# A change to a kernel

A Trainium2 kernel in raw Bass. Each change is traced through the code before it is run; then its result is given, and at the end why.

## The inputs

From the reference program:

~~~python
D_MODEL = 1024
BATCH = 1
SEQ = 256
DEPTH = 1
DEC_BATCH = 8
DEC_SEQ = 8
PAST_LEN = 1024
PAGE_SIZE = 128
HEAD_DIM = 64
N_HEADS = D_MODEL // HEAD_DIM
A_HEADS = N_HEADS // 2
B_HEADS = N_HEADS - A_HEADS
B_KV_HEADS = 2
B_GROUP = B_HEADS // B_KV_HEADS
A_PATTERNS = ((128, 1), (512, 4), (2048, 16))
A_BUF_MAX = 2048
CMP_LEN = 32
CMP_STRIDE = 16
CMP_HID = 256
SEL_BLOCK = 64
SEL_TOPN = 16
WIN = 512
BAND_BLOCK = 128
SEL_QBLOCK = 16
ROPE_THETA = 500000.0
ROT_DIM = HEAD_DIM // 4
ATTN_SCALE = HEAD_DIM ** -0.5
PEER_HEADS = 8
PEER_KEYS = 128
PEER_EXPERTS = PEER_KEYS * PEER_KEYS
PEER_DK = 256
PEER_TOPK = 16
PEER_CHUNK = 256
LN_EPS = 1e-5
DN_ALPHA = (2 * DEPTH) ** 0.25
DN_BETA = (8 * DEPTH) ** -0.25
PROJ_SIZES = (A_HEADS * HEAD_DIM,) * 3 + (B_HEADS * HEAD_DIM,) + (B_KV_HEADS * HEAD_DIM,) * 6 + (3 * B_HEADS,)
PROJ_DIM = sum(PROJ_SIZES)
kernel_name = 'hymba_longnet_nsa_peer'
~~~

The reference program's inputs, by name, type and shape:

~~~text
x_prompt: float32 [1, 256, 1024]
x_sample: float32 [8, 8, 1024]
cache_a_k: float32 [1, 8, 1024, 8, 64]
cache_a_v: float32 [1, 8, 1024, 8, 64]
cache_cmp_k: float32 [1, 80, 128, 2, 64]
cache_cmp_v: float32 [1, 80, 128, 2, 64]
cache_sel_k: float32 [1, 80, 128, 2, 64]
cache_sel_v: float32 [1, 80, 128, 2, 64]
cache_win_k: float32 [1, 8, 512, 2, 64]
cache_win_v: float32 [1, 8, 512, 2, 64]
page_table: int32 [8, 8]
w_in: float32 [1, 1024, 2840]
w_o: float32 [1, 1024, 1024]
cmp_pe_k: float32 [1, 32, 64]
cmp_w1_k: float32 [1, 2048, 256]
cmp_w2_k: float32 [1, 256, 64]
cmp_pe_v: float32 [1, 32, 64]
cmp_w1_v: float32 [1, 2048, 256]
cmp_w2_v: float32 [1, 256, 64]
ln1_g: float32 [1, 1024]
ln1_b: float32 [1, 1024]
ln2_g: float32 [1, 1024]
ln2_b: float32 [1, 1024]
peer_wq: float32 [1, 1024, 2048]
peer_k1: float32 [1, 8, 128, 128]
peer_k2: float32 [1, 8, 128, 128]
peer_u: float32 [1, 16384, 1024]
peer_v: float32 [1, 16384, 1024]
~~~

## The kernel

This version passes the check below. Parts that the changes do not touch are left out, as marked.

~~~python
from contextlib import ExitStack
import numpy as np
import concourse.bass as bass
from concourse import mybir
F32 = mybir.dt.float32
F32R = mybir.dt.float32r
BF16 = mybir.dt.bfloat16
I32 = mybir.dt.int32
U32 = mybir.dt.uint32
ALU = mybir.AluOpType
ACT = mybir.ActivationFunctionType
AX = mybir.AxisListType
class Names:
    pass
P = 128
# ... lines 16 to 19 left out
NT = 8
# ... lines 21 to 23 left out
PAST = 1024
HD = 64
HEADS = 8
KVH = 2
G = HEADS // KVH
SCALE = HD ** -0.5
NEG = -1e30
ROT = HD // 4
# ... lines 32 to 35 left out
HK_VA, HK_KC, HK_VC, HK_VS, HK_VW, HK_GL, HK_W = 0, 512, 640, 768, 896, 1024, 1048
HR_QB, HR_QR, HR_QA, HR_KA, HR_KS, HR_W = 0, 512, 1024, 1536, 2048, 2304
ROPED = (HR_W - HR_QR) // HD
WCOLS = [512, 512, 512, 280, 512, 512]
WOFF = [KD * c for c in np.cumsum([0] + WCOLS).tolist()]
QB0, QR0, QA0, KA0, KS0, KW0, NTT = 0, 4, 8, 12, 16, 17, 18
PAGES = PAST // P
CMP_W1 = 16
NC_S = 63
NC_P = 15
NC_ALL = 64 + NC_P
PE_BLOCK = 80
NG_ALL = 8 * (PAGES + 3)
C0_W = P + 2 * TILES * HALF
BIG_LOW = 2 * KVH * 16 * HD
BIG_RT = BIG_LOW + 512
BIG_W2 = BIG_RT + 4 * ROPED * HALF
BIG_PE = BIG_W2 + 2 * 2 * HD
BIG_END = BIG_PE + 2 * CMP_W1
def project_block(nc, d, t, s):
    with ExitStack() as ctx:
        sb = lambda n, sh, dt=F32: ctx.enter_context(nc.sbuf_tensor(n, sh, dt))
        xT = t.big[:, 0:KD * ROWS].rearrange("p (k n) -> p k n", k=KD)
        xh, xl = sb("x_hi", [P, KD, HWC], F32R), sb("x_lo", [P, KD, SEQ], F32R)
        w = [x[:, 1024 * y:1024 * (y + 1)] for x in (t.ca, t.big[:, BIG_END:BIG_END + 2048]) for y in range(2)][0:3]
        wh, wl = sb("w_in_hi", [P, 2, 2 * 512], F32R), sb("w_in_lo", [P, 2, 2 * 512], F32R)
        low = t.big[0:64, BIG_LOW:BIG_LOW + 512]
        hr2 = t.mid[:, 0:2 * HR_W].rearrange("p (i n) -> p i n", i=2)
        hr = [hr2[:, 0], hr2[:, 1], t.OT[:].rearrange("p k n -> p (k n)")[:, 0:HR_W]]
        idle = sb("idle_columns", [P, 512], BF16)
        rt = t.big[:, BIG_RT:BIG_W2].rearrange("p (x g n) -> p x g n", x=4, g=ROPED)
        ps = [t.psum[:, i] for i in range(6)]
        pt = [t.psum[:, 6 + i].rearrange("p (c n) -> p c n", n=P) for i in range(2)]
        block = ctx.enter_context(nc.Block())
        hk, TT, c0 = t.hk, t.TT, t.c0
        def places(n, i):
            r = RT[i]
            if n == 3:
                return [(hr[i][0:r, HR_KS:HR_W], 0, 256), (hk[0:r, i, HK_GL:HK_W], 256, 280)]
            dst = hr[i][0:r, 512 * (n + (n > 0)):512 * (n + (n > 0)) + 512] if n < 3 else hk[0:r, i, 512 * (5 - n):512 * (6 - n)]
            return [(dst, 0, 512)]
        ident = c0[:, 0:P]
        nblk = len(WCOLS)
        steps = [(n, x) for n in range(nblk) for x in range(4)]
        rows_turned = [t.psum[:, a, 0:SEQ] for a in range(2)]
        @block.sync
        def _(sp):
            for u, (n, x) in enumerate(steps):
                c = 2 * WCOLS[n]
                if n == 0:
                    sp.dma_start(xT[:, 2 * x:2 * x + 2], d.xT[:, 2 * x:2 * x + 2]).then_inc(s[f"x_in{x}"], 16)
                if u >= 3:
                    sp.wait_ge(s["w_lo"], u - 2)
                sp.dma_start(w[u % 3][:, 0:c], d.w_in[:, WOFF[n] + x * c:WOFF[n] + (x + 1) * c]).then_inc(s[f"w_in{u % 3}"], 16)
                if (n, x) == (1, 0):
                    sp.dma_start(c0[:], d.c0).then_inc(s["c0"], 16)
                    sp.dma_start(t.pe, d.pe).then_inc(s["c0"], 16)
                    sp.dma_start(t.ptab[:], d.page_table).then_inc(s["ptab"], 16)
                if (n, x) == (2, 0):
                    sp.dma_start(t.w1k, d.w1k).then_inc(s["w1"], 16)
                if (n, x) == (3, 0):
                    sp.dma_start(t.w1v, d.w1v).then_inc(s["w1"], 16)
            sp.wait_ge(s["evac"], 3 * (nblk - 1))
            for i in range(TILES):
                sp.dma_start(d.o_kv[P * i:P * i + RT[i], :], hk[0:RT[i], i, 512:1024]).then_inc(s["out_kv"], 16)
            for i in range(TILES):
                r, o = RT[i], P * i
                sp.wait_ge(s["roped"], i + 1)
                sp.dma_start(d.o_ak[o:o + r, :], hr[i][0:r, HR_KA:HR_KS]).then_inc(s["out0"], 16)
                sp.dma_start(d.o_ksw[o:o + r, :], hr[i][0:r, HR_KS:HR_W]).then_inc(s["out0"], 16)
            sp.wait_ge(s["evac"], 3 * nblk)
            for i in range(TILES):
                sp.dma_start(d.o_av[P * i:P * i + RT[i], :], hk[0:RT[i], i, 0:512]).then_inc(s["out0"], 16)
            sp.wait_ge(s["out_kv"], 48)
            sp.wait_ge(s["out0"], 16 * 9)
        @block.tensor
        def _(pe):
            def turn(i):
                pe.wait_ge(s["c0"], 32)
                pe.wait_ge(s["roped"], i + 1)
# ... lines 116 to 121 stand in the diff
                                          ident[0:RT[i], 0:RT[i]])
                    mm.then_inc(s["turned"], 1)
            def turn_prompt(a):
                for i in range(2):
                    mm = pe.transpose(rows_turned[a][:, P * i:P * i + P], hk[:, i, HK_KC + P * a:HK_KC + P * a + P], ident)
                mm.then_inc(s["cmp_turn"], 1)
            pe.wait_ge(s["cmp_rp"], 1)
            for x in range(16):
                pe.matmul(t.psum[:, 7], idle[:, 0:P], idle[:], start=True, stop=True)
            for u, (n, x) in enumerate(steps):
                pe.wait_ge(s["w_lo"], u + 1)
                c = WCOLS[n]
                for i in range(TILES):
                    if n >= 2 and x == 0:
                        pe.wait_ge(s["evac"], 3 * (n - 2) + i + 1)
                    out = ps[3 * (n % 2) + i]
                    for k in range(2):
                        for y, (a, b) in enumerate(((xh, wh), (xh, wl), (xl, wh))[0:3 if i < 2 else 2]):
                            mm = pe.matmul(out[:, 0:c], a[:, 2 * x + k, P * i:P * i + P], b[:, u % 2, k * c:(k + 1) * c],
                                           start=(x + k + y == 0), stop=(x == 3 and k == 1 and y == (2 if i < 2 else 1)))
                    if x == 3 and i < 2:
                        mm.then_inc(s["proj"], 1)
                mm.then_inc(s["w_used"], 1)
            pe.wait_ge(s["c0"], 32)
            pe.wait_ge(s["evac"], 3 * (nblk - 1))
            for a in range(2):
                turn_prompt(a)
            for i in range(TILES):
                turn(i)
        @block.scalar
        def _(act):
            def evac(n):
                if n:
                    act.wait_ge(s["evac"], 3 * n)
                for i in range(TILES):
                    if i < 2:
                        act.wait_ge(s["proj"], 2 * n + i + 1)
                    else:
                        act.wait_ge(s["w_used"], 4 * (n + 1))
                    if i == 2:
                        c = WCOLS[n]
                        act.activation(low[:, 0:c], ps[3 * (n % 2) + 2][64:P, 0:c], ACT.Copy).then_inc(s["h_low"], 1)
                        continue
                    src = ps[3 * (n % 2) + i]
                    for dst, a, b in places(n, i):
                        ins = act.activation(dst, src[:, a:b], ACT.Copy)
                    ins.then_inc(s["evac"], 1)
            for u, (n, x) in enumerate(steps):
                c = 2 * WCOLS[n]
                if n == 0:
                    k = slice(2 * x, 2 * x + 2)
                    act.wait_ge(s[f"x_in{x}"], 16)
                    act.activation(xh[:, k, 0:ROWS], xT[:, k], ACT.Copy)
                act.wait_ge(s[f"w_in{u % 3}"], 16 * (u // 3 + 1))
                if u >= 2:
                    act.wait_ge(s["w_used"], u - 1)
                act.activation(wh[:, u % 2, 0:c], w[u % 3][:, 0:c], ACT.Copy).then_inc(s["w_hi"], 1)
                if n and x == 1:
                    evac(n - 1)
                if u >= 8:
                    if u == 8:
                        act.wait_ge(s["ptab"], 16)
                    load_cmp_pages(act, t, d, s, (u - 8) // PAGES, 0, [u - 8])
            evac(nblk - 1)
            act.wait_ge(s["evac"], 12)
            act.activation(t.gates[:, 0:2, :], hk[:, 0:2, HK_GL:HK_W], ACT.Exp, scale=-1.0).then_inc(s["gate_e"], 1)
            act.activation(t.gates[0:RT[2], 2, :], hk[0:RT[2], 2, HK_GL:HK_W], ACT.Exp, scale=-1.0).then_inc(s["gate_e"], 1)
            def own_pages(a):
                act.wait_ge(s["cmp_turn"], a + 1)
                for k in range(KVH):
                    for x in range(2):
                        src = rows_turned[a][k * HD:(k + 1) * HD].rearrange("p (w g r x) -> p x w r g", w=2, g=8, x=2)[:, x]
                        ins = act.activation(t.cpg[x * HD:(x + 1) * HD, 0, PAGES:PAGES + 2, a, k], src, ACT.Copy)
                ins.then_inc(s["cmp_rp"], 1)
            for i in range(TILES):
                for g in range(5):
                    u, n = 5 * i + g, 4 if g < 4 else 2
                    if u % 2:
                        act.wait_ge(s["turned"], u + 1)
                        act.activation(TT[:, 4 * g:4 * g + n, P * i:P * i + RT[i]], pt[u % 2][:, 0:n, 0:RT[i]], ACT.Copy).then_inc(s["turned_act"], 1)
# ... lines 202 to 204 left out
        def _(ve):
# ... lines 206 to 225 left out
            def evac_last(n):
                ve.wait_ge(s["h_low"], n + 1)
                ve.wait_ge(s["evac"], 3 * n + 2)
                for dst, a, b in places(n, 2):
                    ins = ve.scalar_tensor_tensor(dst, ps[3 * (n % 2) + 2][0:64, a:b], 1.0, low[:, a:b], ALU.mult, ALU.add)
                ins.then_inc(s["evac"], 1)
            def turn_rope(i):
# ... lines 233 to 236 left out
                z = hr[i][0:r, HR_QR:HR_W].rearrange("p (g d) -> p g d", d=HD)
# ... lines 238 to 262 left out
            for g in range(2):
                for k in range(KVH):
# ... lines 265 to 267 left out
        def _(gp):
            gp.memset(idle[:], 0.0)
            gp.memset(t.cpg[:, 0, PAGES + 2], 0.0).then_inc(s["cmp_rp"], 1)
KEEPS = 10 * NB
def keep_copy(gp, d, s, c):
    b, x = c // 10, c % 10
    r = slice(32 * (x % 4), 32 * (x % 4 + 1))
    if x < 4:
        dst, src = d.keep_ak[b, r], d.a_k[b, r, :, NT:PAST]
    elif x < 8:
        r = slice(r.start, min(r.stop, P - 1))
        dst, src = d.keep_av[b, r], d.a_v[b, r.start + 1:r.stop + 1]
    elif x == 8:
        dst, src = d.keep_wk[b], d.w_k[b, :, NT:512]
    else:
        dst, src = d.keep_wv[b], d.w_v[b, 2:P]
    gp.dma_start(dst, src).then_inc(s["kept"], 16)
# ... lines 285 to 317 left out
def compress_block(nc, d, t, s):
    with ExitStack() as ctx:
        sb = lambda n, sh, dt=F32: ctx.enter_context(nc.sbuf_tensor(n, sh, dt))
        hid = sb("cmp_hidden", [P, 2, 2, KVH, NC_ALL])
# ... lines 322 to 328 left out
        pc = sb("smp_cmp", [64, NB, NC_S])
# ... lines 330 to 335 left out
        bank = lambda i: t.psum[:, i]
        ph = [bank(h)[:, 0:2 * (NG_ALL + 1)].rearrange("p (k n) -> p k n", k=KVH) for h in range(2)]
        po = bank(2)
        block = ctx.enter_context(nc.Block())
        pages, w1, w2 = t.cpg, [t.w1k, t.w1v], [t.w2k, t.w2v]
        hk, TT, OT, ident, ca = t.hk, t.TT, t.OT, t.c0[:, 0:P], t.ca
        units = [(b, a) for b in range(NB - 2) for a in range(2)] + [(b, a) for a in range(2) for b in (NB - 2, NB - 1)]
        blocks = lambda b: NC_S if b else NC_ALL
        NK = len(units) - 2
# ... lines 345 to 353 left out
        def _(sp):
            sp.dma_start(t.w2k, d.w2k).then_inc(s["w2"], 16)
            sp.dma_start(t.w2v, d.w2v).then_inc(s["w2"], 16)
            sp.dma_start(t.ca[:], d.ca).then_inc(s["ca"], 16)
            sp.wait_ge(s["gate"], 2)
            sp.dma_start(d.gate_rows, t.gates[0:RT[2], 2, :]).then_inc(s["out0"], 16)
            sp.wait_ge(s["out0"], 16 * 10)
            for br in range(3):
                rows = d.gate_rows.rearrange("(b t) (r h) -> r h t b", t=NT, r=3)[br]
                for h in range(HEADS):
                    sp.dma_start(t.gs[h * NT:(h + 1) * NT, :, br], rows[h], allow_slow_non_contiguous=True).then_inc(s["gs"], 16)
            for b in range(2, NB):
                sp.wait_ge(s["cmp_hid"], 4 * (b - 1))
                load_cmp_pages(sp, t, d, s, b % 2, b * PAGES)
                if b in (3, 5):
                    x = (b - 3) // 2
                    sp.dma_start(t.big[:, 4 * PAST * x:4 * PAST * (x + 1)].rearrange("p (c n) -> p c n", c=4), d.a_k[x]).then_inc(s[f"ld_ka{x}"], 16)
                if b == 4:
                    for x in range(2):
                        sp.dma_start(t.kw[:, x], d.w_k[x]).then_inc(s[f"ld_ka{x}"], 16)
            for x in range(2):
                load_sel_pages(sp, t, d, s, x)
            sp.wait_ge(s["cmp_hid"], 2 * NK)
            sp.dma_start(t.va[:, 0].rearrange("p j n -> p (j n)"), d.a_v[0]).then_inc(s["ld_v0"], 16)
            sp.wait_ge(s["p_pv"], NU)
            for x in range(2):
                sp.dma_start(t.vw[:, x].rearrange("p j n -> p (j n)"), d.w_v[x]).then_inc(s[f"ld_v{x}"], 16)
            sp.wait_ge(s["p_scores"], NU)
            load_sel_pages(sp, t, d, s, 2)
            sp.wait_ge(s["cmp_hid"], 2 * len(units))
            sp.dma_start(t.va[:, 1].rearrange("p j n -> p (j n)"), d.a_v[1]).then_inc(s["ld_v1"], 16)
        @block.gpsimd
        def _(gp):
            gp.memset(qd[:], 0.0).then_inc(s["diag_zero"], 1)
            gp.memset(qa, 0.0).then_inc(s["diag_zero"], 1)
            gp.memset(qn, 0.0).then_inc(s["diag_zero"], 1)
            gp.memset(pen, 0.0).then_inc(s["diag_zero"], 1)
            gp.wait_ge(s["diag_zero"], 4)
            def q_diag(x):
                i, c, k = PUNITS[last_reader(x)]
                q = {"A": QA0, "cmp": QB0, "win": QR0}[k] + c
                if x >= 4:
                    gp.wait_ge(s["p_scores"], last_reader(x - 4) + 1)
                for e in range(2):
                    h = slice(e * HD, (e + 1) * HD)
                    ins = gp.tensor_copy(qd[h, x % 4, e, :], TT[h, q, P * i:P * i + P])
                ins.then_inc(s["p_q"], 1)
            for x in range(4):
                q_diag(x)
            for u in range(len(units)):
                if u:
                    gp.wait_ge(s["cmp_hid"], 2 * u)
                for x in range(4):
                    keep_copy(gp, d, s, 16 + 4 * u + x)
                for h in range(2):
                    for v in prompt_steps(u, h):
                        for x in range(4, 3 * NU // 4):
                            if last_reader(x - 4) == v:
                                q_diag(x)
        @block.tensor
        def _(pe):
            pe.wait_ge(s["w1"], 32)
            def hidden(u, h, part=range(CMP_W1)):
                b, a = units[u]
                if h == 0:
                    pe.wait_ge(s[f"cmp_pg{b % 2}"], 16 * PAGES * (b // 2 + 1))
                if u and part[0] == 0:
                    pe.wait_ge(s["cmp_gelu"], 2 * (u - 1) + h + 1)
                pages_n = PAGES if b else PAGES + 3
                n = 8 * pages_n
                for c in part:
                    rhs = pages[:, b % 2, 0:pages_n, a, :, c % 8, :].rearrange("p g k b -> p k g b")
                    o = ph[h][:, :, 1:1 + n] if c < 8 else ph[h][:, :, 0:n]
                    mm = pe.matmul(o.rearrange("p k (g b) -> p k g b", b=8), w1[a][:, c, h * P:(h + 1) * P], rhs,
                                   start=(c == 0), stop=(c == CMP_W1 - 1), skip_group_check=True)
                if part[-1] == CMP_W1 - 1:
                    mm.then_inc(s["cmp_hid"], 1)
            def second(u):
                b, a = units[u]
                n = blocks(b)
                if u == 0:
# ... lines 435 to 447 stand in the diff
                                               start=(h == 0), stop=(h == 1))
                mm.then_inc(s["cmp_second"], 1)
            def p_scores(u):
                i, c, k = PUNITS[u]
                n = prompt_shape(u)[0]
                if u >= 2:
                    pe.wait_ge(s["p_masked"], u - 1)
                pe.wait_ge(s["p_q"], prompt_queries(u) + 1)
                keys = {"A": TT[:, KA0 + c, 0:n], "cmp": t.kc[:, NB, 0:min(n, NC_P)], "sel": TT[:, KS0, 0:n], "win": TT[:, KW0, 0:n]}[k]
                for e in range(2):
                    mm = pe.matmul(bank(3 + u % 2)[:, 256 * e:256 * e + n], qd[:, prompt_queries(u) % 4, e, :], keys, start=True, stop=True)
                mm.then_inc(s["p_scores"], 1)
            def p_turn(u):
                n, nk, kr = prompt_shape(u)
                pe.wait_ge(s["p_weighed"], u + 1)
                if u >= 2:
                    pe.wait_ge(s["p_turned_out"], u - 1)
                for e in range(2):
                    for x in range(nk):
                        mm = pe.transpose(bank(5 + u % 2)[0:kr, (2 * e + x) * P:(2 * e + x + 1) * P], pp[:, u % 4, e, x * P:x * P + kr], ident)
                mm.then_inc(s["p_turned"], 1)
            def p_pv(u):
                i, c, k = PUNITS[u]
                n, nk, kr = prompt_shape(u)
                pe.wait_ge(s["p_turned_out"], u + 1)
                g = u // 4
                if k == "cmp" or g and k == "A":
                    pe.wait_ge(s["p_OT"], 2 * g + (k == "cmp"))
                for x in range(nk):
                    for e in range(2):
                        v = {"A": hk[:, x, (2 * c + e) * HD:(2 * c + e + 1) * HD], "cmp": t.vc[0:min(kr, NC_P), NB, e * HD:(e + 1) * HD],
                             "sel": hk[:, x, HK_VS + e * HD:HK_VS + (e + 1) * HD],
                             "win": hk[:, x, HK_VW + e * HD:HK_VW + (e + 1) * HD]}[k]
                        mm = pe.matmul(bank(7)[e * HD:(e + 1) * HD, 0:P], v, pT[0:kr, u % 2, 2 * e + x, :],
                                       start=(x == 0 and k in ("A", "cmp")), stop=(x == nk - 1 and k in ("A", "win")), skip_group_check=True)
                mm.then_inc(s["p_pv"], 1)
            def prompt(u, h):
                for v in prompt_steps(u, h):
                    if v == 0:
                        pe.wait_ge(s["cmp_done"], 1)
                    if v == 4:
                        pe.wait_ge(s["cmp_done"], 2)
                    if v < NU:
                        p_scores(v)
                    if 3 <= v < NU + 3:
                        p_turn(v - 3)
                    if v >= 4:
                        p_pv(v - 4)
            def block_scores():
                pe.wait_ge(s["diag"], 12)
                pe.wait_ge(s["cmp_done"], NK)
                pe.wait_ge(s["p_OT"], NU // 2)
                for b in range(NB):
                    mm = pe.matmul(bank(3)[0:64, b * NC_S:(b + 1) * NC_S], qn[:, 0, b, :], t.kc[:, b, :], start=True, stop=True)
                mm.then_inc(s["i_mm"], 1)
            def block_turn():
                pe.wait_ge(s["i_pc"], 4)
                for b in range(NB):
                    mm = pe.transpose(bank(5)[0:NC_S, b * 64:(b + 1) * 64], pc[:, b, :], ident[0:64, 0:64])
                mm.then_inc(s["i_mm"], 1)
            def block_sums():
                pe.wait_ge(s["i_pc"], 5)
                for b in range(NB):
                    mm = pe.matmul(bank(4)[0:64, b * NSEL:(b + 1) * NSEL], pcT[:, b, :], ca[0:NC_S, CA_OV:CA_OV + NSEL], start=True, stop=True)
                mm.then_inc(s["i_mm"], 1)
            def head_sums():
                pe.wait_ge(s["i_pc"], 6)
                pe.matmul(bank(6)[0:64, 0:NB * NSEL], ca[0:64, CA_GS:CA_GS + 64], x1[:], start=True, stop=True).then_inc(s["i_mm"], 1)
            for u in range(len(units)):
                hidden(u, 0)
                if u == NK:
                    second(u - 1)
                    block_scores()
                if u == NK + 1:
                    block_turn()
                prompt(u, 0)
                if u == NK + 1:
                    hidden(u, 1, range(CMP_W1 // 2))
                    block_sums()
                    hidden(u, 1, range(CMP_W1 // 2, 3 * CMP_W1 // 4))
                    head_sums()
                    hidden(u, 1, range(3 * CMP_W1 // 4, CMP_W1))
                    second(u - 1)
                else:
                    hidden(u, 1)
                    if 1 <= u < NK:
                        second(u - 1)
                prompt(u, 1)
            second(len(units) - 1)
        @block.scalar
        def _(act):
            def p_exp(u):
                n = prompt_shape(u)[0]
                act.wait_ge(s["p_max"], u + 1)
                for e in range(2):
                    v = pp[:, u % 4, e, 0:n]
                    ins = act.activation(v, v, ACT.Exp, bias=nm[:, 2 * u + e:2 * u + e + 1], accum_out=sm[:, 2 * u + e:2 * u + e + 1])
                ins.then_inc(s["p_exp"], 1)
            def p_out(u):
                n, nk, kr = prompt_shape(u)
                act.wait_ge(s["p_turned"], u + 1)
                if u >= 2:
                    act.wait_ge(s["p_pv"], u - 1)
                src = bank(5 + u % 2)[0:kr, :].rearrange("p (e x q) -> p e x q", e=2, x=2)[:, :, 0:nk, :]
                dst = pT[0:kr, u % 2].rearrange("p (e x) q -> p e x q", e=2)[:, :, 0:nk, :]
                act.activation(dst, src, ACT.Copy).then_inc(s["p_turned_out"], 1)
            def p_OT(u):
                i, c, k = PUNITS[u]
                act.wait_ge(s["p_pv"], u + 1)
                act.activation(OT[:, c + (0 if k == "A" else 4), P * i:P * i + P], bank(7)[:, 0:P], ACT.Copy).then_inc(s["p_OT"], 1)
            def gelu(u, h):
                b, a = units[u]
                n = blocks(b)
                act.wait_ge(s["cmp_hid"], 2 * u + h + 1)
                if b == 0:
                    act.wait_ge(s["cmp_bias"], 2 * a + h + 1)
                if u >= 2:
                    act.wait_ge(s["cmp_second"], u - 1)
                act.activation(hid[:, u % 2, h, :, 0:n], ph[h][:, :, 1:1 + n], ACT.Gelu_apprx_tanh,
                               bias=bias[:, a, h:h + 1]).then_inc(s["cmp_gelu"], 1)
            def prompt(u, h):
                for v in prompt_steps(u, h):
                    if 3 <= v < NU + 3:
                        p_out(v - 3)
                    if v >= 4 and PUNITS[v - 4][2] in ("A", "win"):
                        p_OT(v - 4)
                    if v < NU:
                        p_exp(v)
            for u in range(len(units)):
                gelu(u, 0)
                if u == NK + 1:
                    act.wait_ge(s["i_mm"], 2)
                    act.activation(pcT.rearrange("p b r -> p (b r)"), bank(5)[0:NC_S, :], ACT.Copy).then_inc(s["i_pc"], 1)
                prompt(u, 0)
                if u == NK:
                    act.wait_ge(s["i_pc"], 2)
                    act.activation(pc[:], pc[:], ACT.Exp).then_inc(s["i_pc"], 1)
                gelu(u, 1)
# ... lines 586 to 592 stand in the diff
                ve.wait_ge(s["diag_zero"], 4)
                for c in range(4):
                    for e in range(2):
                        h = slice(e * HD, (e + 1) * HD)
                        n = e * NT
                        ve.tensor_copy(qa[h, :, c, n:n + NT], TT[h, QA0 + c, SEQ:ROWS].rearrange("p (b t) -> p b t", t=NT)).then_inc(s["diag"], 1)
                for x, q0 in enumerate((QB0, QR0)):
                    for e in range(2):
                        h = slice(e * HD, (e + 1) * HD)
                        ve.tensor_copy(qn[h, x, :, e * 32:(e + 1) * 32].rearrange("p b (g t) -> p b g t", t=NT),
                                       TT[h, q0:q0 + G, SEQ:ROWS].rearrange("p g (b t) -> p b g t", t=NT)).then_inc(s["diag"], 1)
            def p_mask(u):
                i, c, k = PUNITS[u]
                n = prompt_shape(u)[0]
                ve.wait_ge(s["p_scores"], u + 1)
                if u >= 4:
                    ve.wait_ge(s["p_turned"], u - 3)
                base, w = {"A": (CA_PA, P), "cmp": (CA_PB, NC_P)}.get(k, (CA_PC, P))
                mask = ca[:, base + w * i:base + w * i + n].unsqueeze(1).broadcast_to([P, 2, n])
                v = pp[:, u % 4, :, 0:n]
                ve.scalar_tensor_tensor(v, bank(3 + u % 2).rearrange("p (e n) -> p e n", e=2)[:, :, 0:n], SCALE, mask, ALU.mult, ALU.add)\
                  .then_inc(s["p_masked"], 1)
                ve.wait_ge(s["p_masked"], u + 1)
                z = nm[:, 2 * u:2 * u + 2]
                if k != "cmp":
                    ve.tensor_reduce(z, v, AX.X, ALU.max, negate=True).then_inc(s["p_max"], 1)
                else:
                    j = (u // 4) + 1
                    ve.tensor_reduce(z, v, AX.X, ALU.max, negate=True).then_inc(s["p_cmax"], 1)
                    ve.wait_ge(s["p_cmax"], j)
                    ve.tensor_scalar(z, z, -NEG * 0.1, None, ALU.min).then_inc(s["p_max"], 1)
            def p_weigh(u):
                i, c, k = PUNITS[u]
                n = prompt_shape(u)[0]
                ve.wait_ge(s["p_exp"], u + 1)
                zs, z = sm[:, 2 * u:2 * u + 2], rs[:, 2 * u:2 * u + 2]
                if k == "cmp":
                    ve.tensor_scalar(zs, zs, TINY, None, ALU.max).then_inc(s["p_csum"], 1)
                    ve.wait_ge(s["p_csum"], u // 4 + 1)
                ve.reciprocal(z, zs).then_inc(s["p_rec"], 1)
                if k != "A":
                    br = KINDS.index(k) - 1
                    gate = t.gates[:, i, br * HEADS:(br + 1) * HEADS].rearrange("p (k g) -> p k g", k=KVH)[:, :, c]
                    ve.wait_ge(s["p_rec"], u + 1)
                    ve.tensor_tensor(z, z, gate, ALU.mult).then_inc(s["p_fac"], 1)
                    ve.wait_ge(s["p_fac"], u - u // 4)
                else:
                    ve.wait_ge(s["p_rec"], u + 1)
                for e in range(2):
                    v = pp[:, u % 4, e, 0:n]
                    ins = ve.tensor_scalar(v, v, rs[:, 2 * u + e:2 * u + e + 1], None, ALU.mult)
                ins.then_inc(s["p_weighed"], 1)
            def compressed(u):
                b, a = units[u]
                ve.wait_ge(s["cmp_second"], u + 1)
                if a == 0:
                    if b == 0:
                        ve.tensor_copy(t.kc[:, NB, 0:NC_P], po[:, 64:NC_ALL])
                    ve.tensor_copy(t.kc[:, b, :], po[:, 0:NC_S]).then_inc(s["cmp_done"], 1)
                else:
                    if b == 0:
                        ve.tensor_copy(t.vc[0:NC_P, NB, :], po[0:NC_P, P:2 * P])
                    ve.tensor_copy(t.vc[:, b, :], po[0:NC_S, 0:P]).then_inc(s["cmp_done"], 1)
            def prompt(u, h):
                for v in prompt_steps(u, h):
                    if v < NU:
                        p_mask(v)
                    if 1 <= v <= NU:
                        p_weigh(v - 1)
            def gates():
                ve.wait_ge(s["gate_e"], 2)
                g2 = [t.gates[:, 0:2, :], t.gates[0:RT[2], 2, :]]
                for a in g2:
                    ve.tensor_scalar(a, a, 1.0, None, ALU.add).then_inc(s["gate_a"], 1)
                ve.wait_ge(s["gate_a"], 2)
                for a in g2:
                    ve.reciprocal(a, a).then_inc(s["gate"], 1)
            over = lambda z: z.unsqueeze(2).broadcast_to([64, NB, NC_S])
            def block_weights():
                ve.wait_ge(s["i_mm"], 1)
                ve.tensor_scalar(pc[:].rearrange("p b n -> p (b n)"), bank(3)[0:64, 0:NB * NC_S], SCALE, None, ALU.mult).then_inc(s["i_dve"], 1)
# ... lines 674 to 705 left out
            for u in range(len(units)):
# ... lines 707 to 724 left out
def attention_block(nc, d, t, s, front):
    with ExitStack() as ctx:
# ... lines 727 to 747 left out
        bank = lambda i: t.psum[:, i]
# ... lines 749 to 786 left out
        def _(pe):
# ... lines 788 to 813 left out
            def turn(b, n):
# ... lines 815 to 824 left out
                elif n == 2:
# ... lines 826 to 834 left out
            def values(b):
# ... lines 836 to 842 left out
                for j in range(8):
# ... lines 844 to 850 left out
                    if j == 5:
                        pe.matmul(cmp, pcT[:, b, :], t.vc[:, b, :], start=True, stop=True)
# ... lines 853 to 886 left out
        def _(act):
            def s_exp(b, n):
# ... lines 889 to 891 left out
                elif n == 1:
# ... lines 893 to 896 left out
            def s_out(b, n):
# ... lines 898 to 902 left out
                if n < 2:
                    ins = act.activation(zA[:, q, 4 * n:4 * n + 4, :].rearrange("p j r -> p (j r)"), o, ACT.Copy)
                elif n == 2:
                    ins = act.activation(zB[:, q, 0:8, :].rearrange("p j r -> p (j r)"), o, ACT.Copy)
                else:
                    act.activation(zB[:, q, 8:12, :].rearrange("p j r -> p (j r)"), o[:, 0:256], ACT.Copy)
                    act.activation(zB[0:NT, q, 12:14, :].rearrange("p j r -> p (j r)"), o[0:NT, 256:384], ACT.Copy)
                    ins = act.activation(zAn[:, q, :], o[0:NT, 384:512], ACT.Copy)
                ins.then_inc(s["s_turned_out"], 1)
            def s_OT(b):
# ... lines 913 to 915 left out
                for e in range(2):
                    h = slice(e * HD, (e + 1) * HD)
                    act.activation(OT[h, 0:4, r], o[h, 0:P].rearrange("p (c q) -> p c q", c=4)[:, :, e * NT:(e + 1) * NT], ACT.Copy)
                    ins = act.activation(OT[h, 4:8, r], o[h, P:P + 64].rearrange("p (k g q) -> p k g q", k=KVH, g=G)[:, e], ACT.Copy)
# ... lines 920 to 995 left out
        self.s, self.first, self.order, self.x, self.psum, self.y, self.lnp, self.bn, self.mv = s, first, order, x, psum, y, lnp, bn, mv
# ... lines 997 to 1061 left out
        mm = pe.matmul(t.psum[:, 5 + 2 * (n % 2), 0:SEQ], u[:, k * P:(k + 1) * P], t.xT[:, k, 0:SEQ], start=(k == 0), stop=(k == KD - 1))
    mm.then_inc(s["hp_mm"], 1)
def early_out(act, d, t, s, n):
# ... lines 1065 to 1068 left out
    act.activation(t.hp[:, m], t.psum[:, 5 + 2 * m, 0:SEQ], ACT.Copy).then_inc(s["hp_out"], 1)
# ... lines 1070 to 1072 left out
def route_block(nc, d, t, s):
    with ExitStack() as ctx:
# ... lines 1075 to 1108 left out
        bank = lambda i: t.psum[:, i]
# ... lines 1110 to 1114 left out
        units = [x for g in by_group for x in g]
        head = lambda u: 8 * units[u][0] + 2 * units[u][1]
# ... lines 1117 to 1143 left out
        def _(pe):
# ... lines 1145 to 1181 left out
            for g in range(4):
# ... lines 1183 to 1187 left out
                for i, l in by_group[g]:
                    u = units.index((i, l))
# ... lines 1190 to 1202 left out
            pe.wait_ge(s["id_sum"], len(units))
# ... lines 1204 to 1212 left out
        def _(act):
            for i in range(TILES):
                norm.root(act, i)
                norm.scale(act, i)
                for x in range(2 * i, 2 * i + 2):
                    c = 4 * (x % 2)
                    act.wait_ge(s["x_turn"], x + 1)
                    act.activation(xT[:, c:c + 4, P * i:P * i + RT[i]], bank(6 + x % 2).rearrange("p (c q) -> p c q", q=P)[:, :, 0:RT[i]],
                                   ACT.Copy).then_inc(s["x_out"], 1)
            act.wait_ge(s["x_out"], 6)
            for g in range(4):
                for j in range(4 * g, 4 * g + 4):
                    act.wait_ge(s["q_mm"], j + 1)
                    act.activation(qT[:, j, :], bank(j % 2)[:, 0:ROWS], ACT.Copy).then_inc(s["q_out"], 1)
                for x in by_group[g]:
                    u = units.index(x)
# ... lines 1229 to 1231 left out
                    act.activation(sc[:, u % 3], bank(2 + u % 2).rearrange("p (j n) -> p j n", n=P), ACT.Copy).then_inc(s["sc_out"], 1)
                    if u in after_unit:
                        early_out(act, d, t, s, after_unit[u])
                if g == 0:
                    act.activation(t.x1h[:], xT[:, :, 0:SEQ], ACT.Copy).then_inc(s["x_hi"], 1)
# ... lines 1237 to 1243 left out
        def _(gp):
# ... lines 1245 to 1248 left out
            for u in range(len(units)):
# ... lines 1250 to 1282 left out
        def _(ve):
# ... lines 1284 to 1294 left out
            def top16(n, base, src, src2, vals, idxs, names):
                a, b, c = names
                for j in range(n):
                    ve.max(vals(j)[:, 0:8], src(j)).then_inc(s[a], 1)
                ve.wait_ge(s[a], base + n)
                for j in range(n):
                    ve.max_index(idxs(j)[:, 0:8], vals(j)[:, 0:8], src(j))
                    ve.match_replace(src2(j), vals(j)[:, 0:8], src(j), LOW).then_inc(s[b], 1)
# ... lines 1303 to 1311 left out
            for u in range(len(units)):
# ... lines 1313 to 1344 left out
            ids_of(len(units) - 1)
# ... lines 1346 to 1350 left out
            ve.wait_ge(s["id_sum"], len(units))
# ... lines 1352 to 1378 left out
def expert_block(nc, d, t, s):
    with ExitStack() as ctx:
# ... lines 1381 to 1406 left out
        bank = lambda i: t.psum[:, i]
# ... lines 1408 to 1420 left out
        def _(sp):
# ... lines 1422 to 1452 left out
            def body(i, k, left):
# ... lines 1454 to 1461 left out
                elif k % 4 and left > 4 + (k % 4 == 3):
# ... lines 1463 to 1545 left out
        def _(act):
# ... lines 1547 to 1549 left out
            def u_hi(q, w):
                act.wait_ge(s[f"ld_u{q}"], w)
                act.activation(uh[:, q], us[:, q], ACT.Copy).then_inc(s["u_hi"], 1)
            def v_hi(p, q):
                act.wait_ge(s[f"ld_v2{q}"], (p - q) * 8 + 16)
                act.wait_ge(s["y_mm"], p + 1)
                act.activation(vh[:, q], vs[:, q], ACT.Copy).then_inc(s["v_hi"], 1)
            def W_out(c, g, r, q):
                act.wait_ge(s["c_mm"], c + 3)
                act.activation(W[:, g % 2, :, bass.ds(r, GT)], slot(q).rearrange("p (r j) -> p j r", j=NE), ACT.Copy)\
# ... lines 1560 to 1581 left out
            def body(i, p, k, n, half, left=NE):
# ... lines 1583 to 1585 left out
                act.activation(hwh[:, q, :], hw[:, q, :], ACT.Copy).then_inc(s["hw_hi"], 1)
# ... lines 1587 to 1589 left out
                if not half and k % 4 == UN - 1:
                    act.wait_ge(s["dots"], p + (DOTS0 + 1))
                    act.activation(hs[:, bass.ds(i * UP + (DOTS0 + k - 3), UN)], h4[:], ACT.Copy).then_inc(s["dots_kept"], 1)
# ... lines 1593 to 1613 left out
        def _(ve):
# ... lines 1615 to 1650 left out
            def body(i, p, k, n, half, left=NE):
                q, m = k % 2, plain(k) % 2
                if k % 4:
                    ve.wait_ge(s["gelu"], n + 1)
                    src = hg[:, m]
                else:
                    ve.wait_ge(s["gelu_p"], i * 2 + (2 * FIRST * half + k // 4 + 1))
                    src = t.hp[:, k // 4]
                ve.wait_ge(s["hw_lo"], p + 1)
                ve.wait_ge(s[f"ld_w{q}"], (p - q) * 8 + 16)
                ve.tensor_tensor(hw[:, q, 0:P], src[:, 0:P], Wt[:, q], ALU.mult)
                ve.tensor_tensor(hw[:, q, P:SEQ].rearrange("p (g r) -> p g r", g=2), src[:, P:SEQ].rearrange("p (g r) -> p g r", g=2),
# ... lines 1663 to 1673 left out
                elif left > UP:
# ... lines 1675 to 1738 left out
def constants():
# ... lines 1740 to 1763 left out
    c, j = 16 * np.arange(NC_S)[:, None], 64 * np.arange(NSEL)[None, :]
    ca[0:NC_S, CA_OV:CA_OV + NSEL] = (c < j + 64) & (c + 32 > j)
# ... lines 1766 to 1770 left out
def layouts(x):
# ... lines 1772 to 1778 left out
    qa, ka, va, qb, kc, vc, ks, vs, kw, vw, gl = [w[:, cut[i]:cut[i + 1]] for i in range(11)]
    pair = [h for g in range(G) for h in (g, g + G)]
    qb = qb.reshape(D, HEADS, HD)[:, pair].reshape(D, 512)
    blocks = [qb, qa, ka, np.concatenate([ks, kw, gl], 1), np.concatenate([kc, vc, vs, vw], 1), va]
    out["w_in"] = np.concatenate([b.reshape(KD, P, -1).transpose(1, 0, 2).reshape(P, -1) for b in blocks], 1)
    pool = lambda n: a[n][0]
    cp = [pool(n).reshape(80, 8, 8, 2, KVH, HD).transpose(0, 3, 5, 4, 2, 1) for n in ("cache_cmp_k", "cache_cmp_v")]
# ... lines 1786 to 1793 left out
    wo = np.concatenate([wo[0:512], wo[512:].reshape(HEADS, HD, D)[pair].reshape(512, D)])
# ... lines 1795 to 1803 left out
    for n in "kv":
        out[f"w1{n}"] = a[f"cmp_w1_{n}"][0].reshape(CMP_W1, P, 256).transpose(1, 0, 2)
        out[f"w2{n}"] = a[f"cmp_w2_{n}"][0].reshape(2, P, HD).transpose(1, 0, 2)
# ... lines 1807 to 1811 left out
FRONT_SEMS = """x_in0 x_in1 x_in2 x_in3 w_hi w_lo w_used h_low proj w_in0 w_in1 w_in2 c0 w1 w2 evac roped out0 out_kv gate gate_e gate_a
turned turned_out turned_act rope_c cmp_pg0 cmp_pg1 cmp_bias cmp_turn cmp_rp cmp_hid cmp_gelu cmp_second cmp_done""".split()
# ... lines 1814 to 1822 left out
def build(nc, d, upto=9):
    with ExitStack() as ctx:
# ... lines 1825 to 1827 left out
        t.psum = ctx.enter_context(nc.psum_tensor("psum", [P, 8, 512], F32))
# ... lines 1829 to 1836 left out
        t.kc = ab("kc", [P, NB + 1, NC_S])
        t.vc = ab("vc", [NC_S, NB + 1, P])
# ... lines 1839 to 1848 left out
        t.pcT = t.mid[0:NC_S, 3072:3584].rearrange("p (b r) -> p b r", b=NB)
        t.pen = t.mid[0:64, 3584:3712].rearrange("p (b j) -> p b j", b=NB)
        t.imp = t.mid[0:64, 3712:3824].rearrange("p (b j) -> p b j", b=NB)
        with ExitStack() as c1:
# ... lines 1853 to 1855 left out
            w2 = t.mid[:, 3824:4080].rearrange("p (a h n) -> p a h n", a=2, h=2)
            t.w2k, t.w2v = w2[:, 0], w2[:, 1]
            t.pe = t.big[:, BIG_PE:BIG_END].rearrange("p (a c) -> p a c", a=2)
            t.cpg = cb("cmp_pages", [P, 2, PAGES + 3, 2, KVH, 8, 8])
            project_block(nc, d, t, s)
            t.pages = [att.enter_context(nc.sbuf_tensor(f"sel_pages{x}", [P, PAGES, 2, P], F32, side="right")) for x in range(2)]
# ... lines 1862 to 1879 left out
def kernel(**inputs):
# ... lines 1881 to 1895 left out
    new = lambda a: a[SEQ:].reshape(1, NB, NT, -1, HD)
    old = lambda a: a[:SEQ].reshape(1, 1, SEQ, -1, HD)
    kc, vc, vs, vw = [o["o_kv"][:, P * i:P * (i + 1)] for i in range(4)]
    ks, kw = o["o_ksw"][:, 0:P], o["o_ksw"][:, P:2 * P]
    join = lambda kept, fresh: np.concatenate([kept, new(fresh)], 2)
    a_k = o["keep_ak"].transpose(0, 3, 2, 1).reshape(1, NB, PAST - NT, HEADS, HD)
    a_v = o["keep_av"].reshape(1, NB, PAST - NT, HEADS, HD)
    w_k = o["keep_wk"].transpose(0, 2, 1).reshape(1, NB, 512 - NT, KVH, HD)
    w_v = o["keep_wv"].reshape(1, NB, 512 - NT, KVH, HD)
    y = o["o_y"]
    return (y[:SEQ].reshape(1, SEQ, D), y[SEQ:].reshape(NB, NT, D),
            old(o["o_ak"]), old(o["o_av"]), old(kc), old(vc), old(ks), old(vs), old(kw), old(vw),
            join(a_k, o["o_ak"]), join(a_v, o["o_av"]), new(kc), new(vc), new(ks), new(vs),
            join(w_k, kw), join(w_v, vw))
~~~

## The check

Each version is built for the chip and then run in the instruction-level simulator with its race detector on. The run must end, and the outputs must be finite and agree with the reference within bounds. A version can fail by a data race, a semaphore race, a deadlock, NaN or inf, wrong values, a read of memory that it has not written, or a refusal by the build. The simulator fills memory that was never written with NaN and refuses most reads of bytes that still belong to an earlier tile.

## Change 1, to the kernel above

~~~diff
--- before.py
+++ after.py
@@ -116,6 +116,7 @@
                 for g in range(5):
                     u = 5 * i + g
                     if u >= 2:
+                        pe.matmul(ps[2], idle[:, 0:P], idle[:], start=True, stop=True)
                         pe.wait_ge(s["turned_act" if u % 2 else "turned_out"], u // 2)
                     for c in range(4 if g < 4 else 2):
                         mm = pe.transpose(pt[u % 2][:, c, 0:RT[i]], hr[i][0:RT[i], (4 * g + c) * P:(4 * g + c + 1) * P],
@@ -435,13 +436,14 @@
                     pe.wait_ge(s["w2"], 32)
                 pe.wait_ge(s["cmp_gelu"], 2 * (u + 1))
                 if u:
-                    pe.wait_ge(s["cmp_done"], u)
+                    pe.wait_ge(s["cmp_done"], u - (u == len(units) - 1))
                 if a == 0:
                     for k in range(KVH):
                         for h in range(2):
                             mm = pe.matmul(po[k * HD:(k + 1) * HD, 0:n], w2[0][:, h, :], hid[:, u % 2, h, k, 0:n], start=(h == 0), stop=(h == 1))
                 else:
                     for x, (c0, c1) in enumerate([(0, NC_S)] if b else [(0, NC_S), (64, NC_ALL)]):
+                        x += u == len(units) - 1
                         for k in range(KVH):
                             for h in range(2):
                                 mm = pe.matmul(po[0:c1 - c0, x * P + k * HD:x * P + (k + 1) * HD], hid[:, u % 2, h, k, c0:c1], w2[1][:, h, :],
@@ -586,7 +588,8 @@
                 prompt(u, 1)
             for u in (len(units) - 2, len(units) - 1):
                 act.wait_ge(s["cmp_second"], u + 1)
-                act.activation(t.vc[:, units[u][0], :], po[0:NC_S, 0:P], ACT.Copy).then_inc(s["cmp_done"], 1)
+                c = P * (u == len(units) - 1)
+                act.activation(t.vc[:, units[u][0], :], po[0:NC_S, c:c + P], ACT.Copy).then_inc(s["cmp_done"], 1)
         @block.vector
         def _(ve):
             def sample_queries():
~~~

### Trace

1. The diff, hunk by hunk.
   - Hunk 1: `turn(i)` gains `pe.matmul(ps[2], idle[:, 0:P], idle[:], start=True, stop=True)` for u >= 2. It writes PSUM bank 2 (512 fp32 columns) and carries no semaphore.
   - Hunk 2: in `second(u)`, the last unit waits `cmp_done` for u - 1 instead of u, and its `x` becomes 1, so columns 128:256 of `po` (bank 2) are written.
   - Hunk 3: the scalar engine's closing copy reads `po[0:NC_S, c:c+P]`, with c = 0 for the first of the two units and 128 for the last.

2. Is the filler operand legal and initialised? `idle` is BF16 [128, 512], so the stationary part is 128x128, the moving part 128x512, and the output is exactly one 2 KiB bank. `gp.memset(idle[:], 0.0)` stands ahead of the memset that raises `cmp_rp`, and PE passed `pe.wait_ge(s["cmp_rp"], 1)` before using the same operand in its 16 opening matmuls. Those matmuls already depend on these bytes, and the new ones read them later in the same block.

3. Is anyone still reading bank 2 when the filler runs? `ps[3 * (n % 2) + 2]` is bank 2 for n = 0, 2, 4 and bank 5 for n = 5. PE calls `turn` after `pe.wait_ge(s["evac"], 3 * (nblk - 1))`, that is 15. Each n gives two increments from scalar and one from `evac_last(n)`. The latter follows `h_low` >= n + 1, so for n = 4 both the scalar read of rows 64:128 and the vector read of rows 0:64 are over at 15. `evac(5)` waits for 15 before adding more, so the count cannot be reached early. The remaining reads touch banks 3, 4, 5, then 0 and 1 (`rows_turned`) and 6 and 7 (`pt`).

4. Filler trips: u = 2 to 14, thirteen in all. Each is followed on PE by transposes that raise `turned`, and the Trainium skill's tensor engine page states that matmuls complete in program order. No live data is overwritten, and the existing waits on `turned_act`/`turned_out` keep their values.

5. Units: NB = 8, so `units` has 12 + 4 = 16 entries and NK = 14. The last are [12] = (6,0), [13] = (7,0), [14] = (6,1), [15] = (7,1). For u = 1 the wait is 1 and for u = 14 it is 14, both unchanged. For u = 15 it falls from 15 to 14.

6. Shapes at u = 15: b = 7, a = 1, so the list has one entry, (0, 63), and x = 0 + 1. The output is `po[0:63, 128:192]` and `po[0:63, 192:256]`, inside the bank. Scalar uses c = 128 for u = 15 and c = 0 for u = 14. Columns and values agree, and `start=True` clears bits without altering the 0:128 data.

7. Does the new column range remove the need for the old wait? Unit 14's result is read by scalar: `act.wait_ge(s["cmp_second"], 15)`, then a read of `po[0:63, 0:128]` in bank 2, then `cmp_done` goes to 15. PE's unit 15 writes the same bank 2 and the same partitions 0:63, covering quadrants 0 and 1. The Trainium skill's PSUM page says TensorE writing while ScalarE reads one bank x quadrant collides even at disjoint columns, and raises `PSUM_COLLISION`.

8. Could another wait order the pair? PE's last program order is: `second(14)`, `prompt(15, 1)`, `second(15)`. In `second(15)` it waits `cmp_gelu` >= 32 and `cmp_done` >= 14.
   - `cmp_gelu` = 32 comes from `gelu(15, 1)`, which scalar issues before the closing loop, hence before the unit 14 copy.
   - `cmp_done` = 14 is already required by `second(14)`.
   - PE's prompt waits name `p_q`, `p_masked`, `p_weighed`, `p_turned_out`, `p_OT` and `cmp_done` <= 2, and their scalar increments come from `prompt`, also ahead of the copy.

   After scalar finishes `gelu(15, 1)` and any prompt work, its copy needs only `cmp_second` = 15, while PE's matmuls need nothing from that copy. Both may run together. The opposite direction has no order either, since the copy does not wait for 16.

9. Could `cmp_done` be a semaphore race instead? Scalar's increment to 15 needs `cmp_second` = 15, after PE saw 14, so the wait for 14 is met only by the earlier fourteen. The second copy waits for `cmp_second` = 16, so its data is complete. No wait can fail to be met: nothing became circular.

10. Weighing: the filler matmuls are ordered by `evac` = 15, and the new column arithmetic is right. The dropped wait leaves scalar's read of bank 2 for unit 14 unordered with PE's write of bank 2 for unit 15. The forecast is a reported PSUM bank conflict, ahead of any value difference.

Verdict before the run: it fails with a data race (chance of passing: 10 in 100).

### Result

The version failed with a data race.

~~~text
PsumBankConflict: PSUM bank conflict (core 0): Activation READ(psum) and the earlier PE WRITE(psum) both use PSUM bank 2, partitions 0-31, and nothing orders them: the earlier instruction is PE instruction #1316 and engine Activation is only synchronized with PE instructions through #1312.
Prior Instruction I-3521 :  PE Matmult out=[dt.float32@psum_set+1216:[[4096, 63], [1, 64]]] in=[dt.float32@rope_then_samples_set+4016:[[4608, 128], [1, 64]], dt.float32@cmp_hidden_set+553:[[632, 128], [1, 63]]] start_tensor_calc=False stop_tensor_calc=True tile_size=(128, 64) tile_position=(0, 0)  update:S[cmp_second]++1
Current Instruction I-3847 : ACT Activation wait:S[cmp_second]>=15 out=[dt.float32@vc_set+768:[[1152, 63], [1, 128]]] in=[dt.float32@psum_set+1024:[[4096, 63], [1, 128]], 0, 1, 0] func=ActivationFunctionType.Copy  update:S[cmp_done]++1
~~~

## Trying a fix

Steps 7 and 8 found it: PE #1316 is `second(15)`'s last matmul, at column 192 of bank 2; Activation's unit 14 copy is synchronized only through #1312. Unit 15 needs another bank: bank 5's last reader, the `pcT` copy, precedes `block_sums` through `i_pc` 5.

~~~diff
--- before.py
+++ after.py
@@ -444,8 +444,8 @@
                 else:
                     for x, (c0, c1) in enumerate([(0, NC_S)] if b else [(0, NC_S), (64, NC_ALL)]):
-                        x += u == len(units) - 1
+                        o = bank(5) if u == len(units) - 1 else po
                         for k in range(KVH):
                             for h in range(2):
-                                mm = pe.matmul(po[0:c1 - c0, x * P + k * HD:x * P + (k + 1) * HD], hid[:, u % 2, h, k, c0:c1], w2[1][:, h, :],
+                                mm = pe.matmul(o[0:c1 - c0, x * P + k * HD:x * P + (k + 1) * HD], hid[:, u % 2, h, k, c0:c1], w2[1][:, h, :],
                                                start=(h == 0), stop=(h == 1))
                 mm.then_inc(s["cmp_second"], 1)
@@ -589,6 +589,6 @@
             for u in (len(units) - 2, len(units) - 1):
                 act.wait_ge(s["cmp_second"], u + 1)
-                c = P * (u == len(units) - 1)
-                act.activation(t.vc[:, units[u][0], :], po[0:NC_S, c:c + P], ACT.Copy).then_inc(s["cmp_done"], 1)
+                o = bank(5) if u == len(units) - 1 else po
+                act.activation(t.vc[:, units[u][0], :], o[0:NC_S, 0:P], ACT.Copy).then_inc(s["cmp_done"], 1)
         @block.vector
         def _(ve):
~~~

Unit 14 stays in bank 2 and unit 15 goes to bank 5, so the relaxed `cmp_done` wait no longer lets two engines meet in one bank. Prompt work is over, since `block_scores` waited for `p_OT` at NU // 2. Semaphore counts are unchanged, and the copy of unit 15 waits for `cmp_second` 16. The remaining risk is a reader of bank 5 in a left-out vector line, which looks unlikely. Chance of passing: 91 in 100.

The patched version passed the check.

The run shows that with separate banks the pair needs no order in the simulator; the two accesses are still unordered, and the patched version was not run on a chip. Another bank was one choice, not the only one: the earlier wait for 15 would also have ordered the pair. It cures the fault without adding a wait and keeps the relaxed `cmp_done` wait, giving up only the shift to columns 128:256. That bank 5 is free, and that `i_pc` 5 comes from the `pcT` copy, rests partly on left-out vector lines; that the prompt work is over rests also on the left-out definitions of `PUNITS`, `NU` and `prompt_steps`. The filler matmul was not tested alone.

## Why change 1 failed

The Trainium skill's PSUM page decides it: a TensorE write and a ScalarE read of one bank and 32-partition quadrant need an order, even at disjoint columns. Before the change `pe.wait_ge(s["cmp_done"], u)` demanded 15 at the last unit, a count that only the finished unit 14 copy supplies. A chip could meet this fault: that page reports error 1004 and wrong data for colliding readers.

The trace in hindsight. Steps 7 and 8 decided it: same bank and quadrants despite separate columns, and no other wait ordering the pair. The counts hold on recounting: 13 filler matmuls, 16 units, NK = 14, and the last wait down from 15 to 14. The filler matmuls into bank 2 stay in the patched version too, and it passes, so step 3's closing by `evac` = 15 stands for the simulator.

To carry over. When a change moves an output to other columns and relaxes the wait on the previous reader, check whether the new place shares its PSUM bank and any of its quadrants. If it does, the write still needs an order against the read whenever the two come from different engines among TensorE, ScalarE and VectorE.
